# A change to a kernel

A Trainium2 kernel in Tile for eight cores. Each change is traced through the code before it is run; then its result is given, and at the end why.

## The inputs

From the reference program:

~~~python
D_MODEL = 1024
BATCH = 1
SEQ = 512
DEPTH = 2
CTX_LEN = 256
GRID_W = 64
HEAD_DIM = 64
EPS = 1e-6
GDN_HEADS = 4
GDN_DK = 64
GDN_DV = 64
GDN_CONV = 3
GDN_CHUNK = 64
ATT_HEADS = 8
ATT_KV_HEADS = 2
ATT_GROUPS = ATT_HEADS // ATT_KV_HEADS
Q_BLOCK = 128
ROPE_THETA = 10000.0
SC_CH = 256
SC_CONV = 3
MIX_WIDTH = GDN_HEADS * GDN_DV + ATT_HEADS * HEAD_DIM + SC_CH
D_FF = 2816
N_EXPERTS = 8
TOP_K = 2
D_FF_EXPERT = 1408
N_DENSE = (DEPTH + 1) // 2
N_MOE = DEPTH // 2
A_QKV = GDN_HEADS * (2 * GDN_DK + GDN_DV)
A_Z = GDN_HEADS * GDN_DV
_SIZES = (A_QKV, A_Z, 2 * GDN_HEADS, 2 * GDN_HEADS,
          ATT_HEADS * HEAD_DIM, ATT_KV_HEADS * HEAD_DIM, ATT_KV_HEADS * HEAD_DIM,
          SC_CH, SC_CH, SC_CH)
IN_COLS = sum(_SIZES)
SPLIT_IDX = tuple(sum(_SIZES[:i + 1]) for i in range(len(_SIZES) - 1))
kernel_name = "hybrid_parallel_gdn_gqa_shortconv_moe_dit"
F32 = jnp.float32
~~~

The reference program's inputs, by name, type and shape, before any split over the cores:

~~~text
x: bfloat16 [1, 512, 1024]
c: bfloat16 [1, 1024]
ctx: bfloat16 [1, 256, 1024]
c_ctx: bfloat16 [1024]
w_mod: bfloat16 [2, 1024, 6144]
b_mod: bfloat16 [2, 6144]
norm1: bfloat16 [2, 1024]
norm2: bfloat16 [2, 1024]
w_in: bfloat16 [2, 1024, 2576]
conv_a: bfloat16 [2, 3, 768]
a_log: bfloat16 [2, 2, 4]
dt_bias: bfloat16 [2, 2, 4]
gdn_norm: bfloat16 [2, 64]
q_norm: bfloat16 [2, 64]
k_norm: bfloat16 [2, 64]
conv_c: bfloat16 [2, 3, 256]
w_out: bfloat16 [2, 1024, 1024]
ffn_w_gate: bfloat16 [1, 1024, 2816]
ffn_w_up: bfloat16 [1, 1024, 2816]
ffn_w_down: bfloat16 [1, 2816, 1024]
router: bfloat16 [1, 1024, 8]
moe_w_gate: bfloat16 [1, 8, 1024, 1408]
moe_w_up: bfloat16 [1, 8, 1024, 1408]
moe_w_down: bfloat16 [1, 8, 1408, 1024]
norm_f: bfloat16 [1024]
~~~

## The kernel

This version passes the check below. Parts that the changes do not touch are left out, as marked.

~~~python
import ml_dtypes
import numpy as np
import concourse.bass as bass
from concourse import mybir
bf = mybir.dt.bfloat16
f32 = mybir.dt.float32
hf = mybir.dt.float16
i32 = mybir.dt.int32
YS = 1.0 / 64
AF = mybir.ActivationFunctionType
OP = mybir.AluOpType
AX = mybir.AxisListType
G8 = [list(range(8))]
D = 1024
KT = 8
EPS = 1e-6
NB16 = 17
NB32 = 3
NA16 = 5
NA32 = 1
def input_shard_spec():
    mesh = ("core_a", "core_b", "hbm")
    return {
        "w_mod": (None, None, mesh),
        "b_mod": (None, mesh),
        "ffn_w_gate": (None, None, mesh),
        "ffn_w_up": (None, None, mesh),
        "moe_w_gate": (None, mesh, None, None),
        "moe_w_up": (None, mesh, None, None),
        "moe_w_down": (None, mesh, None, None),
    }
def _tables():
    i = np.arange(128)
    I, J = i[:, None], i[None, :]
# ... lines 35 to 80 left out
def kernel(tc, ins, outs):
    nc = tc.nc
    from contextlib import ExitStack
    with ExitStack() as st:
        st.enter_context(tc.manual_schedule(engines={mybir.EngineType.SP}))
        _body(tc, nc, ins, outs, st)
def _body(tc, nc, ins, outs, st):
    from contextlib import ExitStack
    V, S, P, T = nc.vector, nc.scalar, nc.gpsimd, nc.tensor
# ... lines 90 to 96 left out
    mo_d = nc.inline_tensor(mo_np, name="tbl_mo")
    con = st.enter_context(tc.sbuf_pool(name="con", bufs=1))
    wp = st.enter_context(tc.sbuf_pool(name="wp", bufs=1))
    act = st.enter_context(tc.sbuf_pool(name="act", bufs=1))
# ... lines 101 to 105 left out
    def pg_(name):
        return psg.tile([128, 512], f32, name=name, tag="g")
    def pa_(name):
        return psa.tile([128, 512], f32, name=name, tag="a")
    def small(name="small", tag="small"):
        return pss.tile([128, 512], f32, name=name, tag=tag)
    def keep_clock(region, n):
        N = region.shape[-1]
        for _ in range(n):
            last = T.matmul(region, lhsT=CB[:, 0:128], rhs=CB[:, 0:1].to_broadcast([128, N]), start=True, stop=True)
        return last
    pid_s = nc.sync.partition_id()
    pid_g = P.partition_id()
    CB = con.tile([128, 9 * 128], hf, name="CB")
    vrow = con.tile([52, 128], bf, name="vrow")
    crow = con.tile([16, 128], bf, name="crow")
    xt = sta.tile([128, 6, D], bf, name="xt")
    wmod = [None, None]
    def load_x(t):
        nc.sync.dma_start(out=xt[:, t:t + 2, :], in_=ins["x"][0, t * 128:t * 128 + 256].rearrange("(t p) d -> p t d", p=128))
    def load_wmod(l):
        wmod[l] = wp.tile([128, KT, 768], bf, name="wmod", tag="wo") if l == 0 else act.tile([128, KT, 768], bf, name="wmod1", tag="hall")
        for h in range(4):
            if l == 0 and h in (0, 2):
                load_x({0: 0, 2: 2}[h])
            nc.sync.dma_start(out=wmod[l][:, 2 * h:2 * h + 2, :], in_=ins["w_mod"][l].rearrange("(k p) c -> p k c", p=128)[:, 2 * h:2 * h + 2, :])
    S.dma_start(out=CB[:, 0:128], in_=cb_d[:, 0:128])
    P.dma_start(out=vrow[40:52, :], in_=ins["b_mod"].rearrange("l (c p) -> (l c) p", p=128))
    P.dma_start(out=vrow[0:16, :], in_=ins["norm1"].rearrange("l (k p) -> (l k) p", p=128))
    P.dma_start(out=vrow[16:32, :], in_=ins["norm2"].rearrange("l (k p) -> (l k) p", p=128))
    P.dma_start(out=vrow[32:40, :], in_=ins["norm_f"].rearrange("(k p) -> k p", p=128))
    nc.sync.dma_start(out=crow[0:8, :], in_=ins["c"][0].rearrange("(k p) -> k p", p=128))
    nc.sync.dma_start(out=crow[8:16, :], in_=ins["c_ctx"].rearrange("(k p) -> k p", p=128))
    load_wmod(0)
    nc.sync.dma_start(out=xt[:, 4:6, :], in_=ins["ctx"][0].rearrange("(t p) d -> p t d", p=128))
    ident = CB[:, 0:128]
    bones = CB[:, 128:256]
    m16, m32, m64, m128 = (CB[:, (2 + j) * 128:(3 + j) * 128] for j in range(4))
    rotT = CB[:, 768:896]
    selk = CB[0:64, 896:1024]
    selq = CB[0:64, 1024:1152]
    wi_t = [None, None]
    wz_t = [None, None]
    wi_cols = [None]
    def load_win(l, wi=None, sel=slice(0, 11)):
        if wi is None:
            wi = wp.tile([128, KT, 482], bf, name="wi", tag="wi")
        w = ins["w_in"][l]
        src = lambda off, n: w[:, bass.ds(off, n)].rearrange("(k p) c -> p k c", p=128)
        if wi_cols[0] is None:
            head = pid_s % 4
            kv = pid_s // 4
            wi_cols[0] = (
                (416, 1680 + kv * 64, 64),
                (384, 2320 + pid_s * 32, 32),
                (480, 1024 + pid_s, 1),
                (481, 1032 + pid_s, 1),
                (0, 256 + head * 64, 64),
                (64, 512 + head * 64, 64),
                (256, head * 64, 64),
                (320, 1808 + pid_s * 32, 32),
                (352, 2064 + pid_s * 32, 32),
                (128, 1040 + pid_s * 64, 64),
                (192, 1552 + kv * 64, 64),
            )
        for dst, off, n in wi_cols[0][sel]:
            nc.sync.dma_start(out=wi[:, :, dst:dst + n], in_=src(off, n))
        wi_t[l] = wi
        return wi
    def load_wz(l):
        wz = wp.tile([128, KT, 256], bf, name="wz", tag="wz")
        nc.sync.dma_start(out=wz[:], in_=ins["w_in"][l][:, 768:1024].rearrange("(k p) c -> p k c", p=128))
        wz_t[l] = wz
    vec2 = con.tile([32, 128], bf, name="vec2")
    V.memset(vec2[:], 0.0)
    def load_vec2():
        head_g = pid_g % 4
        h64 = head_g * 64
        c32 = pid_g * 32
        for l in range(2):
            P.dma_start(out=vec2[3 * l:3 * l + 3, :].rearrange("j (a b) -> j a b", a=2),
                        in_=ins["conv_a"][l][:, 256:768].rearrange("j (a b) -> j a b", a=2)[:, :, bass.ds(h64, 64)])
            P.dma_start(out=vec2[6 + 3 * l:9 + 3 * l, 0:64], in_=ins["conv_a"][l][:, bass.ds(h64, 64)])
            P.dma_start(out=vec2[16 + 3 * l:19 + 3 * l, 0:32], in_=ins["conv_c"][l][:, bass.ds(c32, 32)])
        P.dma_start(out=vec2[12:14, 0:64], in_=ins["q_norm"][:, :])
        P.dma_start(out=vec2[12:14, 64:128], in_=ins["k_norm"][:, :])
        P.dma_start(out=vec2[14:16, 0:64], in_=ins["gdn_norm"][:, :])
        P.dma_start(out=vec2[14:16, 64:128], in_=ins["gdn_norm"][:, :])
    sc4 = con.tile([128, 4], bf, name="sc4")
    inclT_t = con.tile([128, 128], f32, name="inclT")
    inclT = inclT_t[:]
    MK = con.tile([128, 2, 128], bf, name="MK")
    SG = con.tile([76, 24], bf, name="SG")
    CS = con.tile([128, 2, 768], hf, name="CS")
    cosT, sinT = CS[:, 0, :], CS[:, 1, :]
    oh = con.tile([128, 8], f32, name="oh")
    rt = con.tile([128, KT, 8], bf, name="rt")
    xo = sta.tile([96, D], bf, name="xo")
    def loads_behind_mod(gate):
        y = nc.sync
        wi = load_win(0, None, slice(0, 0))
        g = P.tensor_copy(wi[0:1, 0, 480:481], gate)
        with tc.issue_after(g.ins):
            load_vec2()
        load_win(0, wi, slice(0, 2))
        y.dma_start(out=xo[0:64, :], in_=ins["x"][0, bass.ds(pid_s * 64, 64), :])
        y.dma_start(out=xo[64:96, :], in_=ins["ctx"][0, bass.ds(pid_s * 32, 32), :])
        load_win(0, wi, slice(2, 11))
        y.dma_start(out=CB[:, 128:], in_=cb_d[:, 128:])
        y.dma_start(out=inclT, in_=dm_d[bass.ds((pid_s // 4) * 128, 128), :])
        y.dma_start(out=MK[:], in_=mk_d[bass.ds((pid_s // 4) * 128, 128), :].rearrange("p (a b) -> p a b", a=2))
        y.dma_start(out=SG[:], in_=sg_d[:, :])
        for i, nm in enumerate(("a_log", "dt_bias")):
            y.dma_start(out=sc4[:, 2 * i:2 * i + 2], in_=ins[nm].rearrange("l a b -> (a b) l")[bass.ds(pid_s, 1), :].to_broadcast([128, 2]))
        load_wz(0)
        y.dma_start(out=CS[:], in_=cs_d[:, :].rearrange("p (a b) -> p a b", a=2))
        y.dma_start(out=oh[:], in_=oh_d[bass.ds(pid_s, 1), :].to_broadcast([128, 8]))
        y.dma_start(out=rt[:], in_=ins["router"][0].rearrange("(k p) e -> p k e", p=128))
    wo_t = [None, None]
    def load_wo(l, wo=None):
        if wo is None:
            wo = wp.tile([128, KT, D], bf, name="wo", tag="wo")
        w = ins["w_out"][l]
        nc.sync.dma_start(out=wo[:, 0:2, :], in_=w[0:256].rearrange("(k p) c -> p k c", p=128))
        for k0, nb, r0 in ((2, 4, 256), (6, 2, 768)):
            src = w[r0:r0 + 128 * nb].rearrange("(r b a) c -> r a b c", b=nb, a=16)
            for r in range(8):
                nc.sync.dma_start(out=wo[16 * r:16 * r + 16, k0:k0 + nb, :], in_=src[r])
        wo_t[l] = wo
    identb = con.tile([128, 128], bf, name="identb")
    V.tensor_copy(identb[:], ident)
    epst = con.tile([128, 1], f32, name="epst")
    V.memset(epst[:], EPS)
    onesb = con.tile([128, 128], bf, name="onesb")
    V.memset(onesb[:], 1.0)
    zero = con.tile([128, 1], bf, name="zero")
    V.memset(zero[:], 0.0)
    onesf = con.tile([128, 128], f32, name="onesf")
    P.memset(onesf[:], 1.0)
    identf = con.tile([128, 128], f32, name="identf")
    V.tensor_copy(identf[:], ident)
    tc.keep_in_program_order(S.preload_act_table_set("natural_log_exp_and_others"))
    def tp_small(src, n, name):
        ps = psa.tile([128, 1024], bf, name="tp_" + name, tag="a")
        T.transpose(ps[:, 0:n], src, identb[0:n, 0:n])
        o = con.tile([128, n], f32, name=name)
        V.tensor_copy(o[:], ps[:, 0:n])
        return o
    ct = tp_small(crow[:], 16, "ct")
    sg = con.tile([128, 16], f32, name="sg")
# ... lines 256 to 258 left out
    sT = con.tile([128, KT, 2], hf, name="sT")
# ... lines 260 to 265 left out
    def do_mod(l):
        nonlocal vt
        pt = pg_("modpt")
        for k in range(KT):
            for c in range(6):
                mod_last = T.matmul(pt[:, 2 * c:2 * c + 2], lhsT=wmod[l][:, k, c * 128:(c + 1) * 128], rhs=sT[:, k, :], start=(k == 0 and c == 0), stop=(k == KT - 1 and c == 5))
        if vt is None:
            with tc.issue_after(mod_last.ins):
                vt = tp_small(vrow[:], 52, "vt")
        mine = con.tile([128, 12], f32, name=f"mmine{l}")
        V.tensor_tensor(out=mine[:].rearrange("p (c a) -> p c a", a=2), in0=pt[:, 0:12].rearrange("p (c a) -> p c a", a=2),
                        in1=vt[:, 40 + 6 * l:46 + 6 * l].unsqueeze(2).to_broadcast([128, 6, 2]), op=OP.add)
        return mine
    def share_mod(l, mine):
        full = con.tile([128, 8, 12], f32, name=f"mfull{l}")
        allgather(full[:], mine[:], "R p f -> S p R f")
        mod[l] = full[:].rearrange("p r (c a) -> p (r c) a", a=2)
    def allgather(dst, src, pat):
        with tc.collective(replica_groups=G8, shared_outs=[dst], sems=1) as cc:
            (r,) = cc.sems
            inc = cc.remote_dma_broadcast_einops(dst, src, remote_sem=r, repeat=pat)
            cc.wait_inc(r, inc, acquire=[dst])
    def alltoall(pairs):
        with tc.collective(replica_groups=G8, shared_outs=[d for d, _, _ in pairs], sems=len(pairs)) as cc:
            for sem, (d, s, pat) in zip(cc.sems, pairs):
                inc = cc.remote_dma_broadcast_einops(d, s, remote_sem=sem, rearrange=pat, sizes={"a": 16} if " a)" in pat else None)
                cc.wait_inc(sem, inc, acquire=[d])
    def gain(l, norm, j, name):
        g = con.tile([128, KT, 2], f32, name=name)
        gain.last = V.scalar_tensor_tensor(out=g[:], in0=mod[l][:, j * 8:j * 8 + 8, :], scalar=1.0,
                               in1=norm.unsqueeze(2).to_broadcast([128, KT, 2]), op0=OP.add, op1=OP.mult)
        return g
    mine0 = do_mod(0)
# ... lines 299 to 301 left out
    xT = act.tile([128, KT, 96], f32, name="xT")
    loads_behind_mod(mine0[0:1, 0:1])
    ss = con.tile([128, 6], f32, name="ss")
    rs0 = con.tile([128, 6], f32, name="rs0")
    xn = sta.tile([128, 6, D], hf, name="xn")
    for t in range(6):
        junk = sta.tile([128, D], bf, name="junk", tag=f"junk{t % 2}")
        if t in (3, 5):
            V.scalar_tensor_tensor(out=junk[:], in0=xt[:, t, :], scalar=1.0, in1=xt[:, t, :], op0=OP.mult, op1=OP.mult, accum_out=ss[:, t:t + 1])
        else:
            S.activation(junk[:], xt[:, t, :], AF.Square, accum_out=ss[:, t:t + 1])
        if t % 2:
            with tc.high_priority():
                S.activation(rs0[:, t - 1:t + 1], ss[:, t - 1:t + 1], AF.Ln, scale=1.0 / D, bias=epst[:])
                S.activation(rs0[:, t - 1:t + 1], rs0[:, t - 1:t + 1], AF.Exp, scale=-0.5)
            with ExitStack() as es:
                if t > 1:
                    es.enter_context(tc.issue_after(G0_ins.ins))
                for u in (t - 1, t):
                    V.tensor_scalar_mul(xn[:, u, :], xt[:, u, :], rs0[:, u:u + 1])
    keep_clock(small("warm")[:], 11)
    def norm_mod(l, norm, jsc, jsh, h, nl, ncx, tagname):
        n = nl + ncx
        g = gain(l, norm, jsc, f"g{tagname}")
        sq = act.tile([128, KT, 96], bf, name="nsq", tag="nsq")
        for kk in (slice(0, 4), slice(4, 8)):
            S.activation(sq[:, kk, 0:n], xT[:, kk, 0:n], AF.Square)
        t1 = act.tile([128, KT, 96], f32, name="nt1", tag="nt1")
        parts = [(half, p) for half in range(2) for p in ((V, 4 * half, 4 * half + 3), (P, 4 * half + 3, 4 * half + 4))]
        for half, (eng, k0, k1) in parts:
            for a, lo, m in ((0, 0, nl), (1, nl, ncx)):
                if m:
                    eng.tensor_tensor(out=t1[:, k0:k1, lo:lo + m], in0=xT[:, k0:k1, lo:lo + m], in1=g[:, k0:k1, a:a + 1].to_broadcast([128, k1 - k0, m]), op=OP.mult)
        ps = small("nps")
        for k in range(KT):
            T.matmul(ps[:, 0:n], lhsT=onesb[:], rhs=sq[:, k, 0:n], start=(k == 0), stop=(k == KT - 1))
        rs = act.tile([128, 96], f32, name="nrs", tag="nrs")
        S.activation(rs[:, 0:n], ps[:, 0:n], AF.Ln, scale=1.0 / D, bias=epst[:])
        S.activation(rs[:, 0:n], rs[:, 0:n], AF.Exp, scale=-0.5)
        for half, (eng, k0, k1) in parts:
            K = slice(k0, k1)
            eng.tensor_tensor(out=t1[:, K, 0:n], in0=t1[:, K, 0:n], in1=rs[:, 0:n].unsqueeze(1).to_broadcast([128, k1 - k0, n]), op=OP.mult)
            for a, lo, m in ((0, 0, nl), (1, nl, ncx)):
                if m:
                    norm_mod.last = eng.tensor_tensor(out=h[:, K, lo:lo + m], in0=t1[:, K, lo:lo + m],
                                      in1=mod[l][:, jsh * 8 + k0:jsh * 8 + k1, a:a + 1].to_broadcast([128, k1 - k0, m]), op=OP.add)
    def gather_h(dst, src):
        pieces = [(dst[:, :, 2 * i:2 * i + 2, :], src[:, 2 * i:2 * i + 2, :]) for i in range(4)]
        with tc.collective(replica_groups=G8, shared_outs=[d for d, _ in pieces], sems=4) as cc:
            incs = [cc.remote_dma_broadcast_einops(d, x, remote_sem=cc.sems[i], repeat="R p k f -> S p R k f") for i, (d, x) in enumerate(pieces)]
            for i, (d, _) in enumerate(pieces):
                cc.wait_inc(cc.sems[i], incs[i], acquire=[d])
    def residual(l, j, ps3, nl, ncx, sc=64.0):
        gs = act.tile([128, KT, 2], f32, name="gs", tag="gs", bufs=2)
        V.tensor_scalar_mul(gs[:], mod[l][:, j * 8:j * 8 + 8, :], sc)
        for hh in range(2):
            for a, lo, m in ((0, 0, nl), (1, nl, ncx)):
                if not m:
                    continue
                ks = slice(4 * hh, 4 * hh + 4)
                t = act.tile([128, 4, 64], f32, name="rtmp", tag="rtmp", bufs=2)
                V.tensor_tensor(out=t[:, :, 0:m], in0=ps3[hh][:, :, lo:lo + m],
                                in1=gs[:, 4 * hh:4 * hh + 4, a:a + 1].to_broadcast([128, 4, m]), op=OP.mult)
                V.tensor_tensor(out=xT[:, ks, lo:lo + m], in0=xT[:, ks, lo:lo + m], in1=t[:, :, 0:m], op=OP.add)
    dirv = V.partition_id() // 4
    dirg = pid_g // 4
    dira = S.partition_id() // 4
    FWD = (4, 5, 0, 1, 2, 3)
    BWD = (5, 4, 3, 2, 1, 0)
    def slot(s, d):
        df = BWD[s] - FWD[s]
        return FWD[s] + d * df if df >= 0 else FWD[s] - d * (-df)
    v2t = None
    def mixer(l, hr, hown, hl):
        with tc.sbuf_pool(name=f"mix{l}", bufs=1, reuse_waits="tile") as mp:
            _mixer(l, hr, hown, hl, mp)
    def _mixer(l, hr, hown, hl, mp):
# ... lines 379 to 381 left out
        HALF = ((0, 512), (512, 256))
        def t16(name, np_=128, n=768):
            return mp.tile([np_, n], hf, name=name, tag="t16", bufs=NB16)
        def a16(name, np_=128):
            return mp.tile([np_, 768], hf, name=name, tag="a16", bufs=NA16)
        def proj(M0, M1, n_tok, name, alloc):
            out = []
            for lo, n in HALF:
                if lo >= n_tok:
                    continue
                ps = alloc(name)
                for k in range(KT):
                    T.matmul(ps[0:M1 - M0, 0:n], lhsT=wi[:, k, M0:M1], rhs=hr(k, lo, n), start=(k == 0), stop=(k == KT - 1))
                out.append((ps, lo, n))
            return out
        def proj_part(out, M0, M1, ks):
            for ps, lo, n in out:
                for k in ks:
                    T.matmul(ps[0:M1 - M0, 0:n], lhsT=wi[:, k, M0:M1], rhs=hr(k, lo, n), start=(k == 0), stop=(k == KT - 1))
        def padded(name, np_):
            t = t16(name, np_, 772)
            P.memset(t[:, 0:1], 0.0)
            P.memset(t[:, 513:514], 0.0)
            P.memset(t[:, 770:772], 0.0)
            return t
        def diag3(np_, col, name):
            dg = mp.tile([128, 3, 128], hf, name="dg" + name, tag="dg" + name)
            for j in range(3):
                P.tensor_scalar(out=dg[0:np_, j, 0:np_], in0=CB[0:np_, 0:np_], scalar1=v2t[0:np_, col + j:col + j + 1], scalar2=0.0, op0=OP.mult, op1=OP.add)
            return dg
        def conv(xc, dg, np_, name, n_tok, alloc):
            out = []
            for lo, n in HALF:
                if lo >= n_tok:
                    continue
                off = 0 if lo == 0 else 513
                ps = alloc("cv" + name)
                for j in range(3):
                    T.matmul(ps[0:np_, 0:n], lhsT=dg[0:np_, j, 0:np_], rhs=xc[0:np_, off + j:off + j + n], start=(j == 0), stop=(j == 2))
                out.append((ps, lo, n))
            return out
        def unpad(t, np_, lo, n):
            o = 1 + lo if lo < 512 else 2 + lo
            return t[0:np_, o:o + n]
        if last:
            keep_clock(small("warm")[:], 22)
            outA = [(pg_("psA"), lo, n) for lo, n in HALF]
            outC = [(pg_("psC"), lo, n) for lo, n in HALF if lo < nq]
            for kq in range(2):
                proj_part(outA, 0, 128, range(2 * kq, 2 * kq + 2))
        ab = mp.tile([128, 2, 6], f32, name="ab", tag="ab")
        vch = mp.tile([128, 6, 96], hf, name="vch", tag="vch")
        for tt in range(2):
# ... lines 435 to 437 left out
            for t in range(3):
                for p0, pn, lh in hl(3 * tt + t):
                    for k in range(KT):
                        vab_last = T.matmul(vab3[p0:p0 + pn, t, :], lhsT=lh(k), rhs=wi[:, k, 384:482], start=(k == 0), stop=(k == KT - 1))
            V.tensor_scalar(out=ab[:, 0, ts], in0=vab3[:, :, 96], scalar1=sc4[:, 2 + l:3 + l], scalar2=None, op0=OP.add)
            V.tensor_scalar(out=ab[:, 1, ts], in0=vab3[:, :, 97], scalar1=-1.0, scalar2=None, op0=OP.mult)
            V.tensor_copy(vch[:, ts, :], vab3[:, :, 0:96])
        vtok = vch[:, :, 32:96]
        if not last:
            nonlocal v2t
            with tc.issue_after(vab_last.ins):
                v2t = tp_small(vec2[:], 32, "v2t")
                V.tensor_scalar_mul(v2t[:, 14:16], v2t[:, 14:16], YS)
        with (tc.issue_after(norm_mod.last.ins) if last else ExitStack()):
            dgA, dgQ, dgU = diag3(128, 3 * l, "A"), diag3(64, 6 + 3 * l, "Q"), diag3(32, 16 + 3 * l, "U")
        ea = mp.tile([128, 1], f32, name="ea", tag="ea")
        S.activation(ea[:], sc4[:, l:l + 1], AF.Exp)
        e1 = mp.tile([128, 2, 6], f32, name="e1", tag="e1")
        S.activation(e1[:], ab[:], AF.Abs)
# ... lines 457 to 459 left out
        g6 = lambda name: mp.tile([128, 6], f32, name=name, tag=name)
        be = g6("be")
        S.activation(be[:], e1[:, 1, :], AF.Exp, scale=-1.0)
        la = mp.tile([128, 6], f32, name="la", tag="la")
        V.tensor_scalar(out=la[:], in0=e1[:, 0, :], scalar1=ea[:], scalar2=-1.0, op0=OP.mult, op1=OP.mult)
        gps = small("gps")
        T.matmul(gps[:, 0:6], lhsT=inclT, rhs=la[:], start=True, stop=True)
        T.matmul(gps[:, 8:14], lhsT=onesf[:], rhs=la[:], start=True, stop=True)
        gg = mp.tile([128, 2, 6], f32, name="gg", tag="gg")
# ... lines 469 to 471 left out
        hml = mp.tile([128, 76], bf, name="hml", tag="hml")
        P.memset(hml[:], 0.0)
        res = mp.tile([128, 12], f32, name="res", tag="res", bufs=2)
# ... lines 475 to 478 left out
        gtp = pss.tile([76, 128], bf, name="gtp", tag="small")
        T.transpose(gtp[:], hml[:], identb[:])
        GR = mp.tile([76, 128], bf, name="GR", tag="GR")
# ... lines 482 to 507 left out
        sqk = mp.tile([64, 2, 768], bf, name="sqk", tag="t32", bufs=NB32)
# ... lines 509 to 516 left out
        rsl = mp.tile([128, 768], f32, name="rsl", tag="t32", bufs=NB32)
# ... lines 518 to 530 left out
        def bt(name):
            return mp.tile([128, 6, 128], hf, name=name, tag="t16", bufs=NB16)
        SGb = lambda j, n=128: SG[:, j:j + 1].to_broadcast([76, n])
        p3 = lambda ps, np_=128: ps[0:np_, 0:384].rearrange("p (c i) -> p c i", i=128)
        dN, dT = bt("dN"), bt("dT")
        egb = t16("egb", 64)
        def decay(which, out):
            for h in range(2):
                hs = slice(3 * h, 3 * h + 3)
                ps = pg_("dec")
                T.matmul(p3(ps), lhsT=identb[:], rhs=MK[:, which:which + 1, :].to_broadcast([128, 3, 128]), start=True, stop=False)
                for i in range(3):
                    c = 3 * h + i
# ... lines 544 to 555 left out
        KD = mp.tile([128, 6, 64], hf, name="KD", tag="KD")
        N1, N1T = bt("N1"), bt("N1T")
        HS = (slice(0, 3), slice(3, 6))
        bc3 = lambda m: m.unsqueeze(1).to_broadcast([128, 3, 128])
        for h in range(2):
            ps = pg_("kk")
            for i in range(3):
                kk_last = T.matmul(ch(ps, i), lhsT=ch(kT, 3 * h + i), rhs=ch(kT, 3 * h + i), start=True, stop=True)
            V.tensor_tensor(out=A[:, HS[h], :], in0=p3(ps), in1=dN[:, HS[h], :], op=OP.mult)
            V.tensor_tensor(out=N1[:, HS[h], :], in0=A[:, HS[h], :], in1=bc3(m16), op=OP.mult)
            tps = pss.tile([128, 3, 128], hf, name="tpsA", tag="small")
# ... lines 567 to 570 left out
        def masked(src, m, name):
            t = bt(name)
            for h in range(2):
                P.tensor_tensor(out=t[:, HS[h], :], in0=src[:, HS[h], :], in1=bc3(m), op=OP.mult)
            return t
# ... lines 576 to 608 left out
        def zgroup(a):
            for k in range(KT):
                T.matmul(zps[:, a * 96:a * 96 + 96], lhsT=wz[:, k, a * 128:a * 128 + 128], rhs=hown[:, k, :], start=(k == 0), stop=(k == KT - 1))
        with tc.issue_after(kk_last.ins):
            zgroup(0)
        N4 = lev(N2T, N2, "N4")
        N4T = lev(N2, N2T, "N4T", engs=(V, S))
        with tc.issue_after(kk_last.ins):
            zgroup(1)
        P4 = lev(P2T, N4, "P4", add=(P2,))
        P4T = lev(N4, P2T, "P4T", add=(P2T,), engs=(V, S))
        N8 = lev(N4T, N4, "N8")
        xcU = mp.tile([32, 772], hf, name="xcU", tag="xcU")
# ... lines 622 to 624 left out
        cht = pss.tile([32, 768], hf, name="cht", tag="tp")
        for t in range(6 if not last else 4):
            with tc.issue_after(kk_last.ins):
                T.transpose(cht[:, t * 128:(t + 1) * 128], vch[:, t, 0:32], ident)
        for lo, n in HALF:
            if lo < nq:
                V.tensor_tensor(out=unpad(xcU, 32, lo, n), in0=cht[:, lo:lo + n], in1=ccs[:, lo:lo + n], op=OP.mult)
        X = lev(P4T, N8, "X16", add=(P4,))
        XT = lev(N8, P4T, "X16T", add=(P4T,), engs=(V, S))
        Z = lev(E32, XT, "Z32")
        Y = lev(E32T, X, "Y32", engs=(V, S))
        XT2 = lev(X, Z, "XT32", add=(XT,))
        X = lev(XT, Y, "X32", add=(X,), engs=(V, S))
        XT = XT2
        Z = lev(E64, XT, "Z64")
        XT = lev(X, Z, "XT64", add=(XT,))
        decay(0, dT)
        for h in range(2):
            kvt = pss.tile([128, 3, 128], hf, name="kvt", tag="small")
            for i in range(3):
                T.transpose(kvt[:, i, :], ch(kv, 3 * h + i), ident)
            bc64 = lambda t: t[:, HS[h]].unsqueeze(2).to_broadcast([128, 3, 64])
            V.tensor_tensor(out=R[:, HS[h], 0:64], in0=kvt[:, :, 64:128], in1=bc64(be), op=OP.mult)
            V.tensor_tensor(out=R[:, HS[h], 64:128], in0=kvt[:, :, 0:64], in1=bc64(beg), op=OP.mult)
# ... lines 649 to 651 left out
        UW = lev(XT, W2, "UW", add=(W1,))
        alI = mp.tile([64, 6, 64], f32, name="alI", tag="alI")
        P.tensor_tensor(out=alI[:], in0=identf[0:64, 0:64].unsqueeze(1).to_broadcast([64, 6, 64]), in1=al[0:64, :].unsqueeze(2).to_broadcast([64, 6, 64]), op=OP.mult)
        MB = mp.tile([64, 6, 128], f32, name="MB", tag="t32", bufs=NB32)
        for h in range(2):
# ... lines 657 to 663 left out
        MBo = mp.tile([64, 6, 128], f32, name="MBo", tag="t32", bufs=NB32)
        for s in range(6):
            V.tensor_copy(MBo[:, s:s + 1, :], MB[:, bass.ds(slot(s, dirv), 1), :])
        So = mp.tile([64, 6, 64], f32, name="So", tag="So")
        P.memset(So[:, 0, :], 0.0)
        V.tensor_copy(So[:, 1, :], MBo[:, 0, 64:128])
        for s in range(1, 5):
            sp = small("sp")
            T.matmul(sp[0:64, 0:64], lhsT=MBo[:, s, 0:64], rhs=So[:, s, :], start=True, stop=True)
            V.tensor_tensor(out=So[:, s + 1, :], in0=sp[0:64, 0:64], in1=MBo[:, s, 64:128], op=OP.add)
        Sn = mp.tile([64, 6, 64], hf, name="Sn", tag="Sn")
        for s in range(6):
            P.tensor_copy(Sn[:, bass.ds(slot(s, dirg), 1), :], So[:, s:s + 1, :])
        nt = 64 if last else 96
        Yc = mp.tile([32, 8, nt], hf, name=f"Yc{l}")
        Ya = mp.tile([64, 8, nt], hf, name=f"Ya{l}")
        Yg = mp.tile([64, 8, nt], hf, name=f"Yg{l}")
        qd = t16("qd", 64)
        qe = t16("qe", 64)
        def toks(t, lo, n):
            return t[:, :, 0:64].rearrange("p s f -> p s f") if lo == 0 else t[:, :, 64:96]
        def ysrc(ps, lo, n, np_):
            return ps[0:np_, 0:n].rearrange("p (s f) -> p s f", f=64 if lo == 0 else 32)
        for lo, n in HALF:
# ... lines 688 to 690 left out
            ps = pg_("egp")
            for i, c in enumerate(cs_):
                T.matmul(ps[0:64, i * 128:(i + 1) * 128], lhsT=SGb(c, 64), rhs=GR[:], start=True, stop=True)
            S.activation(egb[:, lo:lo + n], ps[0:64, 0:n], AF.Exp)
            V.tensor_tensor(out=qd[:, lo:lo + n], in0=qT[:, lo:lo + n], in1=egb[:, lo:lo + n], op=OP.mult)
            ps = pg_("qk")
            for i, c in enumerate(cs_):
                T.matmul(ch(ps, i), lhsT=ch(kT, c), rhs=ch(qT, c), start=True, stop=True)
            V.tensor_tensor(out=qkd[:, cs_[0]:cs_[-1] + 1, :], in0=ps[:, 0:n].rearrange("p (c i) -> p c i", i=128), in1=dT[:, cs_[0]:cs_[-1] + 1, :], op=OP.mult)
        for lo, n in HALF:
# ... lines 701 to 703 left out
            qw = pg_("qw")
            for i, c in enumerate(cs_):
                T.matmul(qw[0:64, i * 128:(i + 1) * 128], lhsT=UW[:, c, 64:128], rhs=qkd[:, c, :], start=True, stop=True)
            V.tensor_tensor(out=qe[:, lo:lo + n], in0=qd[:, lo:lo + n], in1=qw[0:64, 0:n], op=OP.subtract)
        for lo, n in HALF:
# ... lines 709 to 711 left out
            op_ = pg_("op")
            for i, c in enumerate(cs_):
                o = op_[0:64, i * 128:(i + 1) * 128]
                T.matmul(o, lhsT=UW[:, c, 0:64], rhs=qkd[:, c, :], start=(i == 0), stop=False)
            for i, c in enumerate(cs_):
                o = op_[0:64, i * 128:(i + 1) * 128]
                T.matmul(o, lhsT=Sn[:, c, :], rhs=qe[:, c * 128:(c + 1) * 128], start=False, stop=(c == cs_[-1]))
            (S.copy if lo else V.tensor_copy)(toks(Yg, lo, n), ysrc(op_, lo, n, 64))
        sqb = mp.tile([128, 768], bf, name="sqb", tag="a16", bufs=NA16)
        xb = a16("xb")
        rsb = mp.tile([128, 768], f32, name="rsb", tag="a32", bufs=NA32)
        xn = a16("xn")
        with tc.issue_after(kk_last.ins):
            psB = proj(128, 256, 768, "psB", pa_)
        for ps, lo, n in psB:
# ... lines 727 to 748 left out
        zc = mp.tile([128, 192], f32, name="zc", tag="zc")
        V.tensor_scalar_max(zc[:], zps[:, 0:192], -80.0)
        zs = mp.tile([128, 2, 96], f32, name="zs", tag="zs")
# ... lines 752 to 756 left out
        Ycr = mp.tile([128, 2, nt], hf, name=f"Ycr{l}")
        Yar = mp.tile([128, 4, nt], hf, name=f"Yar{l}")
        Ygr = mp.tile([64, 8, nt], hf, name=f"Ygr{l}")
        spread = "R (b a) S f -> S (R a) b f"
        yp = mp.tile([128, 2, 96], hf, name="yp", tag="yp")
        hold = {}
        def first_exchange():
            alltoall([(Ycr[:], Yc[:], spread), (Ygr[:], Yg[:], "R p S f -> S p R f")])
            og = mp.tile([128, 2, 96], f32, name="og", tag="og")
            ygv = Ygr[:].rearrange("p (d a b) f -> p d b a f", d=2, b=2)
            for b in range(2):
                hold["og"] = V.tensor_tensor(out=og[64 * b:64 * b + 64, :, 0:nt], in0=ygv[:, 0, b], in1=ygv[:, 1, b], op=OP.add)
            sqo = mp.tile([128, 2, 96], bf, name="sqo", tag="sqo")
            hold["sqo"] = S.activation(sqo[:, :, 0:nt], og[:, :, 0:nt], AF.Square)
            return og, sqo
        def second_half(og, sqo):
            pso = small("pso")
            hold["pso"] = T.matmul(pso[:, 0:2 * nt], lhsT=bones, rhs=sqo[:, :, 0:nt], start=True, stop=True)
            ro = mp.tile([128, 2, 96], f32, name="ro", tag="ro")
            S.activation(ro[:, :, 0:nt], pso[:, 0:2 * nt].rearrange("p (h n) -> p h n", n=nt), AF.Ln, scale=1.0 / 64, bias=epst[:])
            S.activation(ro[:, :, 0:nt], ro[:, :, 0:nt], AF.Exp, scale=-0.5)
            V.scalar_tensor_tensor(out=og[:, :, 0:nt], in0=og[:, :, 0:nt], scalar=v2t[:, 14 + l:15 + l], in1=zs[:, :, 0:nt], op0=OP.mult, op1=OP.mult)
            V.tensor_tensor(out=yp[:, :, 0:nt], in0=og[:, :, 0:nt], in1=ro[:, :, 0:nt], op=OP.mult)
        def scores(qt):
            lat = qt < 4
            mx = mp.tile([128, 8], f32, name="mx", tag="mx", bufs=4)
            parts = HALF if lat else HALF[1:]
            sps = []
            for j, (lo, n) in enumerate(parts):
                sp = pa_("sc")
                T.matmul(sp[:, 0:n], lhsT=aq[:, qt * 128:(qt + 1) * 128], rhs=ak[:, lo:lo + n], start=True, stop=True)
# ... lines 788 to 793 left out
            pr = a16("pr")
            for j, (lo, n) in enumerate(parts):
                S.activation(pr[:, lo:lo + n], sps[j][:, 0:n], AF.Exp, scale=0.125, bias=mx[:, 2:3], accum_out=mx[:, 4 + j:5 + j])
            if lat:
# ... lines 798 to 800 left out
        def probs(qt, lat, sps, mx, pr):
            kts = range(0 if lat else 4, 6)
            tp = pss.tile([128, 6, 128], hf, name="tpP", tag="tp")
            for kt in kts:
                T.transpose(tp[:, kt, :], pr[:, kt * 128:(kt + 1) * 128], ident)
            PT = mp.tile([128, 6, 128], hf, name="PT", tag="PT", bufs=2)
            S.copy(PT[:, kts[0]:6, :], tp[:, kts[0]:6, :])
            return qt, lat, sps, mx, PT, kts
        def outp(qt, lat, sps, mx, PT, kts):
            ov = sps[-1][:, 256:320]
            for kt in kts:
                T.matmul(ov, lhsT=PT[:, kt, :], rhs=vtok[:, kt, :], start=(kt == kts[0]), stop=(kt == 5))
            ot = mp.tile([128, 64], hf, name="ot", tag="ot", bufs=2)
            S.mul(ot[:], ov, mx[:, 6:7])
            otp = pss.tile([64, 128], hf, name="otp", tag="tp")
            T.transpose(otp[:], ot[:], ident)
            if lat:
                S.mul(Ya[:, 2 * qt:2 * qt + 2, 0:64], otp[:].rearrange("p (s f) -> p s f", f=64), YS)
            else:
                S.mul(Ya[:, 4 * qt - 16:4 * qt - 12, 64:96], otp[:].rearrange("p (s f) -> p s f", f=32), YS)
        NQT = nq // 128
        st1, st2 = {}, {}
        def behind(*names):
            es = ExitStack()
            for n in names:
                es.enter_context(tc.issue_after(hold[n].ins))
            return es
        if l == 0:
            load_wmod(1)
        for i in range(NQT + 2):
# ... lines 831 to 837 left out
            if i == 4:
                second_half(*fe)
            if l == 0 and i == 5:
                mine1[0] = do_mod(1)
            if i >= 2:
                with behind(*(("sqo", "pso") if i == NQT + 1 else ())):
                    outp(*st2[i - 2])
        with behind(*(("pso",) if last else ())):
            keep_clock(small("warm")[:], 2 if last else 5)
        wo = wo_t[l]
        pv = [pg_(f"po{i}")[:, 0:384].rearrange("p (m n) -> p m n", n=96) for i in range(2)]
        for m in range(8):
            for i, (k, y) in enumerate(((6, Ycr[:, 0, :]), (7, Ycr[:, 1, :]), (0, yp[:, 0, 0:nt]), (1, yp[:, 1, 0:nt]))):
                T.matmul(pv[m // 4][:, m % 4, 0:nt], lhsT=wo[:, k, m * 128:(m + 1) * 128], rhs=y, start=(i == 0 and m % 4 == 0), stop=False)
        alltoall([(Yar[:], Ya[:], spread)])
        for m in range(8):
            for b in range(4):
                po_last[0] = T.matmul(pv[m // 4][:, m % 4, 0:nt], lhsT=wo[:, 2 + b, m * 128:(m + 1) * 128], rhs=Yar[:, b, :], start=False, stop=(b == 3 and m % 4 == 3))
        residual(l, 2, pv, 64, 0 if last else 32)
    hT = act.tile([128, KT, 768], hf, name="hT", tag="hall")
    for a, lo, ts in ((0, 0, range(4)), (1, 512, range(4, 6))):
        n = 128 * len(ts)
        for k in range(KT):
            pool_, tag = ((psg, "g"), (psa, "a"))[k % 2]
            ps = pool_.tile([128, 512], hf, name="xtp", tag=tag)
            for i, t in enumerate(ts):
                xtp_last = T.transpose(ps[:, i * 128:(i + 1) * 128], xn[:, t, k * 128:(k + 1) * 128], ident)
            if k % 3 == 1:
                S.activation(hT[:, k, lo:lo + n], ps[:, 0:n], AF.Identity, scale=G0[:, k, a:a + 1], bias=mod[0][:, k, a:a + 1])
            else:
                hT_last = V.tensor_scalar(out=hT[:, k, lo:lo + n], in0=ps[:, 0:n], scalar1=G0[:, k, a:a + 1], scalar2=mod[0][:, k, a:a + 1], op0=OP.mult, op1=OP.add)
    ho = act.tile([128, KT, 96], hf, name="ho0", tag="ho", bufs=2)
    P.tensor_copy(ho[:, :, 0:64], hT[:, :, bass.ds(pid_g * 64, 64)])
    P.tensor_copy(ho[:, :, 64:96], hT[:, :, bass.ds(pid_g * 32 + 512, 32)])
    with tc.issue_after(hT_last.ins), tc.issue_after(xtp_last.ins):
        ps = pss.tile([128, KT, 96], bf, name="xop", tag="small")
        for k in range(KT):
            T.transpose(ps[:, k, :], xo[:, k * 128:(k + 1) * 128], identb[0:96, 0:96])
        S.copy(xT[:], ps[:])
    start.close()
    FF = wp.tile([128, 2, KT, 352], bf, name="FF", tag="FF")
    FD = [None]
    def later():
        nc.sync.dma_start(out=FF[:, 0], in_=ins["ffn_w_gate"][0].rearrange("(k p) c -> p k c", p=128))
        nc.sync.dma_start(out=FF[:, 1], in_=ins["ffn_w_up"][0].rearrange("(k p) c -> p k c", p=128))
        load_wo(0)
        FD[0] = wp.tile([128, 22, D], bf, name="FD", tag="ffb")
        wd = ins["ffn_w_down"][0]
        for m in range(2):
            nc.sync.dma_start(out=FD[0][:, 8 * m:8 * m + 8, :], in_=wd.rearrange("(r c) d -> c r d", r=8)[m * 128:m * 128 + 128])
        for r in range(8):
            nc.sync.dma_start(out=FD[0][16 * r:16 * r + 16, 16:22, :], in_=wd[352 * r + 256:352 * r + 352].rearrange("(b a) d -> a b d", a=16))
    po_last, mine1 = [None], [None]
    mixer(0, lambda k, lo, n: hT[:, k, lo:lo + n], ho, lambda t: [(0, 128, lambda k: hT[:, k, t * 128:(t + 1) * 128])])
    h2 = act.tile([128, KT, 96], hf, name="h2", tag="ho", bufs=2)
    norm_mod(0, n2(0), 4, 3, h2, 64, 32, "n2l0")
    ha = act.tile([128, 8, KT, 96], hf, name="ha", tag="hall")
    gather_h(ha[:], h2[:])
    share_mod(1, mine1[0])
    wi1 = wp.tile([128, KT, 482], bf, name="wi", tag="wi")
# ... lines 898 to 903 left out
    ft = fp_.tile([128, 3, 768], hf, name="ft")
    fr = fp_.tile([128, 22, 96], hf, name="fr")
    keep_clock(small("warm")[:], 13)
    for m in range(3):
        M = 128 if m < 2 else 96
        pgu = [(pg_("pg"), pg_("pu")), (pa_("pg"), pa_("pu"))]
        order = [(kq, hh) for kq in range(4) for hh in range(2)] if m == 0 else [(kq, hh) for hh in range(2) for kq in range(4)]
        for kq, hh in order:
            for w, ps in enumerate(pgu[hh]):
                for k in range(2 * kq, 2 * kq + 2):
                    T.matmul(ps[0:M, 0:384], lhsT=FF[:, w, k, m * 128:m * 128 + M], rhs=ha[:, 4 * hh:4 * hh + 4, k, :], start=(k == 0), stop=(k == KT - 1))
        for hh in range(2):
            sgt = fp_.tile([128, 384], f32, name="sgt", bufs=3)
# ... lines 917 to 921 left out
    for i in range(2):
        for ks in (range(16), range(16, 22)):
            for mo in range(4 * i, 4 * i + 4):
                for k in ks:
                    T.matmul(pdv[i][:, mo % 4, :], lhsT=FD[0][:, k, mo * 128:(mo + 1) * 128], rhs=fr[:, k, :], start=(k == 0 and mo % 4 == 0), stop=(k == 21 and mo % 4 == 3))
    residual(0, 5, pdv, 64, 32)
    fst.close()
    tc.keep_in_program_order(S.preload_act_table_set("natural_log_exp_and_others"))
    h1 = act.tile([128, KT, 96], hf, name="h1", tag="ho", bufs=2)
    norm_mod(1, n1(1), 1, 0, h1, 64, 32, "n1l1")
    hb = act.tile([128, 8, KT, 96], hf, name="hb", tag="hall")
    gather_h(hb[:], h1[:])
    MG = wp.tile([128, 2, KT, 1408], bf, name="MG", tag="ffb")
    P.tensor_copy(MG[0:1, 0, 0, 0:1], hb[0:1, 0, 6, 0:1])
    nc.sync.dma_start(out=MG[:, 0], in_=ins["moe_w_gate"][0, 0].rearrange("(k p) c -> p k c", p=128))
    nc.sync.dma_start(out=MG[:, 1], in_=ins["moe_w_up"][0, 0].rearrange("(k p) c -> p k c", p=128))
    def hr1(k, lo, n):
        if lo < 512:
            return hb[:, lo // 64:(lo + n) // 64, k, 0:64]
        lo -= 512
        return hb[:, lo // 32:(lo + n) // 32, k, 64:96]
    def hl1(t):
        if t < 4:
            return [(64 * j, 64, lambda k, r=2 * t + j: hb[:, r, k, 0:64]) for j in range(2)]
        return [(32 * j, 32, lambda k, r=4 * (t - 4) + j: hb[:, r, k, 64:96]) for j in range(4)]
    mixer(1, hr1, h1, hl1)
    mpool = st.enter_context(tc.sbuf_pool(name="moe", bufs=1, reuse_waits="tile"))
    hm = mpool.tile([128, 4, D], bf, name="hm")
    MT = mpool.tile([128, 644], hf, name="MT")
    am = mpool.tile([128, 11, 512], bf, name="am")
    yT = mpool.tile([128, 4, D], bf, name="yT")
    part = mpool.tile([128, 4, 8, 2, 64], bf, name="part")
    rd = mpool.tile([128, 4, 8, 128], bf, name="rd")
    MD = mpool.tile([128, 11, D], bf, name="MD")
    Sel = wp.tile([128, 4, 512], bf, name="Sel", tag="FF")
    nc.sync.dma_start(out=MT[:], in_=mo_d[:, :])
    iota1, tri = MT[:, 0:512], MT[:, 512:640]
    gs = act.tile([128, KT, 2], f32, name="gs", tag="gs", bufs=2)
    V.tensor_scalar_mul(gs[:], mod[1][:, 40:48, :], 1.0 / YS)
    h3 = act.tile([128, KT, 64], hf, name="h3", tag="ho", bufs=2)
    norm_mod(1, n2(1), 4, 3, h3, 64, 0, "n2l1")
    ht = mpool.tile([64, D], bf, name="ht")
    for i in range(2):
        ps = pss.tile([64, 512], hf, name="htp", tag=("small", "tp")[i])
# ... lines 966 to 971 left out
    rk = lambda name, *sh: mpool.tile([64, *sh], f32, name=name)
    rk2 = lambda name, *sh: mpool.tile([128, *sh], f32, name=name)
# ... lines 974 to 993 left out
    P.tensor_copy(MD[0:1, 0, 0:1], hm[0:1, 0, 512:513])
    nc.sync.dma_start(out=MD[:], in_=ins["moe_w_down"][0, 0].rearrange("(k p) c -> p k c", p=128))
    ce8, ce, msk = rk2("ce8", 4, 8), rk2("ce", 4), mpool.tile([128, 5], hf, name="msk")
    V.memset(msk[:, 4:5], 0.0)
    V.tensor_tensor(out=ce8[:], in0=combs[:], in1=oh[:].unsqueeze(1).to_broadcast([128, 4, 8]), op=OP.mult)
    V.tensor_reduce(out=ce[:], in_=ce8[:], axis=AX.X, op=OP.add)
    V.tensor_scalar(out=msk[:, 0:4], in0=ce[:], scalar1=0.0, scalar2=None, op0=OP.is_gt)
    pps = pa_("pos")
    T.matmul(pps[:, 0:5], lhsT=tri, rhs=msk[:], start=True, stop=False)
    for b in range(4):
        pos_last = T.matmul(pps[:, b + 1:5], lhsT=onesb[:], rhs=msk[:, b:b + 1].to_broadcast([128, 4 - b]), start=False, stop=(b == 3))
    cnt = mpool.tile([1, 7], f32, name="cnt")
    cnti = mpool.tile([1, 7], i32, name="cnti")
# ... lines 1007 to 1009 left out
    c0 = V.tensor_copy(cnti[0:1, 0:1], cnt[0:1, 0:1])
    with tc.issue_after(c0.ins):
        for b in range(4):
            sel_done = V.tensor_scalar(out=Sel[:, b, :], in0=iota1, scalar1=posm[:, b:b + 1], scalar2=None, op0=OP.is_equal)
    with tc.issue_after(sel_done.ins):
        V.tensor_scalar(out=cnt[0:1, 1:4], in0=MT[0:1, 641:644], scalar1=-1.0, scalar2=None, op0=OP.add)
        V.tensor_scalar(out=cnt[0:1, 1:4], in0=cnt[0:1, 1:4], scalar1=cnt[0:1, 0:1], scalar2=None, op0=OP.is_lt)
# ... lines 1017 to 1019 left out
    EPE, EDV = mybir.EngineType.PE, mybir.EngineType.DVE
# ... lines 1021 to 1024 left out
    rv = [None] + [V.shape_register(j) for j in range(3)]
    keep_clock(small("warm")[:], 6)
    with tc.issue_after(pos_last.ins):
        keep_clock(small("warm")[:], 3)
    n0 = load(0, 512, EPE)
    set0 = T.move_shape([rp[0]], [[(1, n0)]])
    hsel = act.tile([128, KT, 512], bf, name="hsel", tag="hall")
    pers = [pg_("m0"), pg_("m1"), pa_("m2"), pa_("m3")]
    for p in pers:
        T.matmul(p[:], lhsT=zero[:].to_broadcast([128, 128]), rhs=zero[:].to_broadcast([128, 512]), start=True, stop=True)
    SelT = wp.tile([128, 4, 512], bf, name="SelT", tag="wz")
    yF = wp.tile([128, KT, 512], bf, name="yF", tag="wo")
    dg = mpool.tile([128, 4, 128], hf, name="dg")
    wt = mpool.tile([128, 4, 2], bf, name="wt")
    wlo = rk2("wlo", 4)
    wsl = mpool.tile([128, 4], f32, name="wsl")
    pst = mpool.tile([128, 512], hf, name="pst")
    evac = lambda i: S.copy if i % 2 else V.tensor_copy
    with tc.issue_after(set0.ins):
# ... lines 1044 to 1048 left out
        for m in range(11):
            if m == 3:
                with tc.issue_after(sel_last.ins):
                    nj = [load(j, 512, EPE, EDV) for j in range(1, 4)]
                    ni = [load(j, 128, EPE) for j in range(4, 7)]
# ... lines 1054 to 1063 left out
            sgt = mpool.tile([128, 512], f32, name="sgm", bufs=2)
            S.activation(sgt[:], pp[0][:], AF.Silu)
            V.scalar_tensor_tensor(out=am[:, m, :], in0=pp[1][:], scalar=YS, in1=sgt[:], op0=OP.mult, op1=OP.mult)
            if m == 0:
                with tc.issue_after(sel_done.ins):
                    V.tensor_tensor(out=dg[:], in0=ident.unsqueeze(1).to_broadcast([128, 4, 128]), in1=posm[:].unsqueeze(2).to_broadcast([128, 4, 128]), op=OP.mult)
                pb = small("posb")
                T.matmul(pb[:], lhsT=onesb[:], rhs=dg[:].rearrange("p t i -> p (t i)"), start=True, stop=True)
                V.tensor_copy(pst[:].rearrange("p (r b a) -> p b r a", r=8, b=4), pb[:].rearrange("p (b r a) -> p b r a", b=4, r=8))
                V.tensor_copy(wt[:, :, 0], ce[:])
                V.tensor_tensor(out=wlo[:], in0=ce[:], in1=wt[:, :, 0], op=OP.subtract)
                V.tensor_copy(wt[:, :, 1], wlo[:])
                wps = small("wps", "tp")
                iop = mpool.tile([128, 4], f32, name="iop")
                V.tensor_copy(iop[:], MT[:, 640:644])
# ... lines 1079 to 1083 left out
                wsa = mpool.tile([128, 4, 2], f32, name="wsa")
                V.tensor_copy(wsa[:], wpv)
                sel_last = V.tensor_tensor(out=wsl[:], in0=wsa[:, :, 0], in1=wsa[:, :, 1], op=OP.add)
    with ExitStack() as dyn:
        dyn.enter_context(tc.issue_after(set1.ins))
        dyn.enter_context(tc.issue_after(set2.ins))
        for mo in range(KT):
            ps = pers[(mo + 2) % 4]
# ... lines 1092 to 1094 left out
        def slots(hh):
            for b in range(4):
                ps = (psg, psa)[b % 2].tile([128, 512], f32, name="ysl", tag="ga"[b % 2])
# ... lines 1098 to 1108 left out
        def scatter(hh):
            for i in range(4):
                mo = 4 * hh + i
                ps = pers[(mo + 2) % 4]
                T.matmul(ps[:], lhsT=yT[:, 0, mo * 128:(mo + 1) * 128], rhs=SelT[:, 0, :], start=True, stop=False)
                for b in range(1, 4):
                    T.matmul(ps[:].shape_from_register(rp[b]), lhsT=yT[:, b, mo * 128:(mo + 1) * 128], rhs=SelT[:, b, :].shape_from_register(rp[b]), start=False, stop=(b == 3))
                pd, pv = part[:, mo // 2, :, mo % 2, :], ps[:].rearrange("p (s f) -> p s f", f=64)
                if i % 2:
                    S.mul(pd, pv, gs[:, mo, 0:1])
                else:
                    V.tensor_scalar(out=pd, in0=pv, scalar1=gs[:, mo, 0:1], scalar2=None, op0=OP.mult)
# ... lines 1121 to 1129 left out
    sq = act.tile([128, KT, 96], bf, name="fsq", tag="nsq")
    yb = mpool.tile([128, KT, 64], bf, name="yb")
    fp = pss.tile([64, D], bf, name="fp", tag="tp")
# ... lines 1133 to 1149 left out
    rs = act.tile([128, 96], f32, name="frs", tag="nrs")
    S.activation(rs[0:64, 0:1], fps[0:64, 0:1], AF.Ln, scale=1.0 / D, bias=epst[0:64, :])
    S.activation(rs[0:64, 0:1], rs[0:64, 0:1], AF.Exp, scale=-0.5)
    yo = mpool.tile([64, D], bf, name="yo")
    V.tensor_scalar_mul(yo[:, 0:512], fp[:, 0:512], rs[0:64, 0:1])
    S.mul(yo[:, 512:1024], fp[:, 512:1024], rs[0:64, 0:1])
    yall = wp.tile([64, 2, 8, 512], bf, name="yall", tag="wo")
# ... lines 1157 to 1163 left out
~~~

## The check

Each version is built for the chip and then run in the instruction-level simulator with its race detector on. The run must end, and the outputs must be finite and agree with the reference within bounds. A version can fail by a data race, a semaphore race, a deadlock, NaN or inf, wrong values, a read of memory that it has not written, or a refusal by the build. The simulator fills memory that was never written with NaN and refuses most reads of bytes that still belong to an earlier tile. Tile gives a tile its slot at its first write; tiles of one tag take their slots in the order in which the code first writes them, while other ready work may be reordered; a deadlock over slots is found when the kernel is built. The race detector takes semaphore waits and drains, with what follows from them, as order. Queue order serves between TensorE's matmuls and transposes, except in the row-tile case below; on another engine it does not order a compute instruction's write after an earlier compute instruction's read, whatever the distance. It also counts as data races, when nothing orders them, two engines on one PSUM bank and 32-partition quadrant, reads included; two matmuls from different row tiles of one tiling mode into one bank and quadrant; and two Pool instructions in which different Q7 cores both read or both write the same 16 partitions, the cores being counted from each operand's start partition. A wait on an engine's compute instruction covers its earlier compute instructions. Most reads of SBUF or PSUM bytes last written under another tensor's name are refused, padding included.

## Change 1, to the kernel above

~~~diff
--- before.py
+++ after.py
@@ -136,7 +136,10 @@
     P.dma_start(out=vrow[32:40, :], in_=ins["norm_f"].rearrange("(k p) -> k p", p=128))
     nc.sync.dma_start(out=crow[0:8, :], in_=ins["c"][0].rearrange("(k p) -> k p", p=128))
     nc.sync.dma_start(out=crow[8:16, :], in_=ins["c_ctx"].rearrange("(k p) -> k p", p=128))
+    sc4 = con.tile([128, 4], bf, name="sc4")
     load_wmod(0)
+    for i, nm in enumerate(("a_log", "dt_bias")):
+        nc.sync.dma_start(out=sc4[:, 2 * i:2 * i + 2], in_=ins[nm].rearrange("l a b -> (a b) l")[bass.ds(pid_s, 1), :].to_broadcast([128, 2]))
     nc.sync.dma_start(out=xt[:, 4:6, :], in_=ins["ctx"][0].rearrange("(t p) d -> p t d", p=128))
     ident = CB[:, 0:128]
     bones = CB[:, 128:256]
@@ -178,20 +181,22 @@
         wz_t[l] = wz
     vec2 = con.tile([32, 128], bf, name="vec2")
     V.memset(vec2[:], 0.0)
-    def load_vec2():
+    def load_vec2(part):
         head_g = pid_g % 4
         h64 = head_g * 64
         c32 = pid_g * 32
-        for l in range(2):
+        for l in (part,):
             P.dma_start(out=vec2[3 * l:3 * l + 3, :].rearrange("j (a b) -> j a b", a=2),
                         in_=ins["conv_a"][l][:, 256:768].rearrange("j (a b) -> j a b", a=2)[:, :, bass.ds(h64, 64)])
             P.dma_start(out=vec2[6 + 3 * l:9 + 3 * l, 0:64], in_=ins["conv_a"][l][:, bass.ds(h64, 64)])
             P.dma_start(out=vec2[16 + 3 * l:19 + 3 * l, 0:32], in_=ins["conv_c"][l][:, bass.ds(c32, 32)])
+        if part == 0:
+            return
         P.dma_start(out=vec2[12:14, 0:64], in_=ins["q_norm"][:, :])
         P.dma_start(out=vec2[12:14, 64:128], in_=ins["k_norm"][:, :])
         P.dma_start(out=vec2[14:16, 0:64], in_=ins["gdn_norm"][:, :])
         P.dma_start(out=vec2[14:16, 64:128], in_=ins["gdn_norm"][:, :])
-    sc4 = con.tile([128, 4], bf, name="sc4")
+    load_vec2(0)
     inclT_t = con.tile([128, 128], f32, name="inclT")
     inclT = inclT_t[:]
     MK = con.tile([128, 2, 128], bf, name="MK")
@@ -206,7 +211,7 @@
         wi = load_win(0, None, slice(0, 0))
         g = P.tensor_copy(wi[0:1, 0, 480:481], gate)
         with tc.issue_after(g.ins):
-            load_vec2()
+            load_vec2(1)
         load_win(0, wi, slice(0, 2))
         y.dma_start(out=xo[0:64, :], in_=ins["x"][0, bass.ds(pid_s * 64, 64), :])
         y.dma_start(out=xo[64:96, :], in_=ins["ctx"][0, bass.ds(pid_s * 32, 32), :])
@@ -215,8 +220,6 @@
         y.dma_start(out=inclT, in_=dm_d[bass.ds((pid_s // 4) * 128, 128), :])
         y.dma_start(out=MK[:], in_=mk_d[bass.ds((pid_s // 4) * 128, 128), :].rearrange("p (a b) -> p a b", a=2))
         y.dma_start(out=SG[:], in_=sg_d[:, :])
-        for i, nm in enumerate(("a_log", "dt_bias")):
-            y.dma_start(out=sc4[:, 2 * i:2 * i + 2], in_=ins[nm].rearrange("l a b -> (a b) l")[bass.ds(pid_s, 1), :].to_broadcast([128, 2]))
         load_wz(0)
         y.dma_start(out=CS[:], in_=cs_d[:, :].rearrange("p (a b) -> p a b", a=2))
         y.dma_start(out=oh[:], in_=oh_d[bass.ds(pid_s, 1), :].to_broadcast([128, 8]))
@@ -315,7 +318,7 @@
                 S.activation(rs0[:, t - 1:t + 1], ss[:, t - 1:t + 1], AF.Ln, scale=1.0 / D, bias=epst[:])
                 S.activation(rs0[:, t - 1:t + 1], rs0[:, t - 1:t + 1], AF.Exp, scale=-0.5)
             with ExitStack() as es:
-                if t > 1:
+                if t > 3:
                     es.enter_context(tc.issue_after(G0_ins.ins))
                 for u in (t - 1, t):
                     V.tensor_scalar_mul(xn[:, u, :], xt[:, u, :], rs0[:, u:u + 1])
@@ -861,11 +864,18 @@
             pool_, tag = ((psg, "g"), (psa, "a"))[k % 2]
             ps = pool_.tile([128, 512], hf, name="xtp", tag=tag)
             for i, t in enumerate(ts):
+                if (a, k, i) == (0, 0, 2):
+                    with tc.issue_after(xtp_last.ins):
+                        keep_clock(small("warm")[:], 6)
                 xtp_last = T.transpose(ps[:, i * 128:(i + 1) * 128], xn[:, t, k * 128:(k + 1) * 128], ident)
-            if k % 3 == 1:
+            if k % 3 == 1 or (a and k == 5):
                 S.activation(hT[:, k, lo:lo + n], ps[:, 0:n], AF.Identity, scale=G0[:, k, a:a + 1], bias=mod[0][:, k, a:a + 1])
             else:
                 hT_last = V.tensor_scalar(out=hT[:, k, lo:lo + n], in0=ps[:, 0:n], scalar1=G0[:, k, a:a + 1], scalar2=mod[0][:, k, a:a + 1], op0=OP.mult, op1=OP.add)
+            for kk, n in (((0, 5), 4),):
+                if (a, k) == kk:
+                    with tc.issue_after(xtp_last.ins):
+                        keep_clock(small("warm")[:], n)
     ho = act.tile([128, KT, 96], hf, name="ho0", tag="ho", bufs=2)
     P.tensor_copy(ho[:, :, 0:64], hT[:, :, bass.ds(pid_g * 64, 64)])
     P.tensor_copy(ho[:, :, 64:96], hT[:, :, bass.ds(pid_g * 32 + 512, 32)])
~~~

### Trace

1. Hunks, in order.
 - a: the `sc4` tile and its two SP loads (columns 0:2 and 2:4) move up; the loads sit between `load_wmod(0)` and the `ctx` load.
 - b: `load_vec2` gains `part`; the l loop runs once; rows 12:16 load only when part is 1; `load_vec2(0)` is called at once; the old `sc4` line goes.
 - c: `loads_behind_mod` calls `load_vec2(1)`.
 - d: the old `sc4` loads go.
 - e: the gate on `G0_ins` changes from `t > 1` to `t > 3`, touching `xn` tiles 2 and 3.
 - f: in the `hT` loop, six `keep_clock` matmuls go before transpose (0,0,2) into tag "small"; `a and k == 5` sends one evacuation to ScalarE; a `for kk, n in (((0, 5), 4),)` loop is added at the end of each k trip, with four more matmuls at (0,5).

2. Hunk a. `pid_s = nc.sync.partition_id()` stands above, so `bass.ds(pid_s, 1)` has its register. The destination `sc4[:, 2*i:2*i+2]` gives columns 0:2 for `a_log` and 2:4 for `dt_bias`, as before. Readers are `sc4[:, 2 + l:3 + l]` and `sc4[:, l:l + 1]` in the mixer, much later; Tile draws the wait from the DMA to them. Nothing else writes `sc4`, and the SP loads wait on no earlier reader. Could the removed block of hunk d carry a wait that something else leaned on? It consists of two plain loads; the wait of `load_win` on the gate copy belongs to `wi`, which still stands before it. Closed.

3. Hunks b and c. Part 0 writes rows 0:3 (128 columns), 6:9 (0:64) and 16:19 (0:32). Part 1 writes 3:6, 9:12, 19:22 and rows 12:16 in both halves. Together these are the rows of the old single call: l=0 and l=1 plus the norms. `V.memset(vec2[:], 0.0)` precedes `load_vec2(0)` in the code, so the write-after-write edge from VectorE to the Pool queue is drawn by Tile. `pid_g` is defined near the top. The reader is `tp_small(vec2[:], 32, "v2t")` in the first mixer, behind all of these writes. Rows 22:32 hold the memset zero. All of it is written before it is read.

4. Hunk e. For t=1 there was no gate before and none now. For t=3 the writes `xn[:, 2, :]` and `xn[:, 3, :]` lose an ordering edge only: their data come from `xt` and `rs0[:, 2:4]`, which is written at t=3 by the Ln and Exp. The edge to `G0_ins` was scheduling order, not data; `xn` does not read G0. For t=5 the gate stays. Closed.

5. Hunk f, the clock matmuls. At (a,k,i) = (0,0,2), `xtp_last` was set by i=1, so the name exists. `keep_clock` writes a [128, 512] fp32 `small` tile, one 2 KiB bank, from `CB[:, 0:128]`, loaded early. Does its `start=True` disturb the open `xtp` tile? That tile has tag "g" or "a"; two live tiles do not share a bank, and the zero region, per the Trainium skill's PSUM page, is only the bank written. Both are TensorE instructions. A later slot-mate of the tile is `xop`, also tag "small", written after by TensorE in queue order. No reader of "warm" exists. Nothing here fails. The pools' `bufs` lines are left out.

6. Hunk f, the changed branch. For a=1, k=5 the test 5 % 3 == 1 is false, so the new term moves it to `S.activation` with scale `G0[:, 5, 1:2]` and bias `mod[0][:, 5, 1:2]`: the same affine map as the VectorE form, legal from PSUM. `hT_last` is next set at k=6 (6 % 3 = 0), so the later `issue_after(hT_last.ins)` keeps its meaning. Closed.

7. Hunk f, the added loop. Its header binds two names: `kk` and `n`. The enclosing loop has `n = 128 * len(ts)` set once per a, before `for k in range(KT)`, in the same function `_body`. Question: does the k body still read `n` after the first trip? The evacuations use `hT[:, k, lo:lo + n]` and `ps[:, 0:n]`. Trips for a=0:
 - start: ts = range(4), n = 512.
 - k=0: V writes `hT[:, 0, 0:512]`. Then the for statement runs its one element, whatever the `if` decides, so n = 4.
 - k=1: S writes `hT[:, 1, 0:4]` from `ps[:, 0:4]`; n stays 4.
 - k=5: V writes `hT[:, 5, 0:4]`; the `if` holds, keep_clock runs 4.
 - k=7: S writes `hT[:, 7, 0:4]`.
 For a=1: n = 256, lo = 512. k=0 writes `hT[:, 0, 512:768]`; k=1 to 7 write only `hT[:, k, 512:516]`.
 The transposes fill columns 0:512 (a=0) or 0:256 (a=1) of their PSUM tiles, but the evacuation drops nearly all of it.

8. Who else writes `hT[:, 1:8, 4:512]` and `[:, 1:8, 516:768]`? `hT` is a fresh `act` tile with tag "hall". The other printed users of that tag, `wmod1`, `ha`, `hb` and `hsel`, come later: `load_wmod(1)` inside mixer 0, the rest after it. No printed line writes those columns, and no earlier tile of the tag has been written there.

9. First readers. `P.tensor_copy(ho[:, :, 0:64], hT[:, :, bass.ds(pid_g * 64, 64)])` reads, on core 0, columns 0:64 for all eight k: 4:64 of k=1..7 were never written. On core 1 it reads 64:128, wholly unwritten for those k. The next copy reads from 512 on in the same state. `hr` in mixer 0, `hT[:, k, lo:lo + n]` with (lo, n) = (0, 512) and (512, 256), reads it all as the matmul's moving operand, and `hl` reads it as `lhsT`. So unwritten bytes are read on every core and every schedule. The simulator's NaN fill is there.

10. Weighing. Hunks a to e and the other parts of f trace clean. The rebinding of `n` is certain: it does not depend on timing. The shapes agree on both sides (4 and 4), so no shape mismatch stops the build there. The forecast is a failure whose first event is the read, in the `ho` copy or the first projections, of `hT` bytes that nothing has written; NaN is the nearest rival name for the same fault.

Verdict before the run: it reads memory that it has not written, or goes out of bounds (chance of passing: 2 in 100).

### Result

The version read memory that it had not written, or went out of bounds.

~~~text
concourse.bass_interp.WorkerFailure: Worker process crashed during simulation: 1 (exit code 1), 2 (exit code 1), 3 (exit code 1), 4 (exit code 1), 5 (exit code 1), 6 (exit code 1), 7 (exit code 1), 8 (exit code 1)
Worker 1 raised RuntimeError: Attempt to read data for sbuf tensor hT_316 (id: 45) accessed memory that's partially uninitialized
(The other workers' errors are in this exception's `raised`, and on stderr.)
~~~

## Trying a fix

Step 7 found this fault: the added header `for kk, n in (((0, 5), 4),)` rebinds `n` to 4. The message's partially uninitialized `hT_316` is that `hT` tile, named here by worker 1; all eight workers crashed. The repair must leave the evacuation width `n` alone, so the loop's count needs another name.

~~~diff
--- before.py
+++ after.py
@@ -873,8 +873,8 @@
             else:
                 hT_last = V.tensor_scalar(out=hT[:, k, lo:lo + n], in0=ps[:, 0:n], scalar1=G0[:, k, a:a + 1], scalar2=mod[0][:, k, a:a + 1], op0=OP.mult, op1=OP.add)
-            for kk, n in (((0, 5), 4),):
+            for kk, nw in (((0, 5), 4),):
                 if (a, k) == kk:
                     with tc.issue_after(xtp_last.ins):
-                        keep_clock(small("warm")[:], n)
+                        keep_clock(small("warm")[:], nw)
     ho = act.tile([128, KT, 96], hf, name="ho0", tag="ho", bufs=2)
     P.tensor_copy(ho[:, :, 0:64], hT[:, :, bass.ds(pid_g * 64, 64)])
~~~

With `nw` as the count, `n` stays 512 and then 256, so every k of `hT` is written over all 768 columns before `ho` and the mixer read it. The four matmuls at (0, 5) remain. What the first fault could have hidden is an ordering trouble: ten clock matmuls in two "small" tiles, the earlier `vec2` and `sc4` loads, or the freed `xn` writes. Those traced clean, which leaves a small risk. Chance of passing: 86 in 100.

The patched version passed the check.

The pass confirms that keeping `n` free of the count clears the read, and that nothing hidden behind it fails the check; the patched version was not run on a chip. The patch cures the fault. It adds no order and gives up no part of the change: the four matmuls at `(0, 5)` stay. Another cure would hoist that `if` out of the one-element loop with a literal 4. The change's other hunks passed together; none was tested alone.

## Why change 1 failed

A Python `for` header assigns its targets in the enclosing function's scope, once per element, and a false inner `if` does not take the assignment back. Before the change, nothing inside `for k in range(KT)` assigned `n`, so `n = 128 * len(ts)`, set once per `a`, served all eight trips.

A chip would be harmed too, by the code: the program itself leaves most of `hT` unwritten, so the projections would take whatever SBUF held (not run).

The trace in hindsight. The forecast was right, and by the right cause. Step 7 decided it, and steps 8 and 9, which hold, carried it to the readers. The first result settles that the read check fires before any NaN reaches an output. Which read was first stays open, as step 10 left it. The patched version's pass agrees with step 10 that hunks a to e and the other parts of f bring no failure of their own, taken together. Step 5 noted that the pools' `bufs` lines are left out; the verdict did not lean on them.

To carry over. When a change adds a Python loop inside a loop body, compare its target names with every variable of the enclosing function that is read after the header without being assigned again, in the same trip, on a later trip or after the loops, because the header rebinds them even when the inner `if` is false.
